# A change to a kernel

A Trainium2 kernel in raw Bass. Each change is traced through the code before it is run; then its result is given, and at the end why.

## The inputs

From the reference program:

~~~python
D_MODEL = 2048
BATCH = 1
SEQ = 256
DEPTH = 1
CHUNK = 64
N_META = 16
Q_BLOCK = 128
EPS = 1e-6
D_SSM = D_MODEL // 2
SSM_GROUP = 16
N_SSM_GROUPS = D_SSM // SSM_GROUP
SSM_STATE = 64
DT_MIN = 1e-3
DT_MAX = 1e-1
MLA_HEADS = 8
QK_NOPE = 128
QK_ROPE = 64
V_HEAD = 128
Q_LORA = 512
KV_LORA = 256
D_ATTN = MLA_HEADS * V_HEAD
ROPE_BASE = 10000.0
D_MIX = D_SSM + D_ATTN
D_IN = D_SSM + Q_LORA + KV_LORA + QK_ROPE
D_FF = 5504
CONV_W = 3
_first_inputs = first_inputs
_narrow_inputs = first_inputs
DEPTH_2 = 2
HEAD_DIM = 128
N_MIXERS = 4
HEADS_PER_MIXER = D_MODEL // HEAD_DIM // N_MIXERS
GROUP_WIDTH = HEADS_PER_MIXER * HEAD_DIM
MIX_WIDTH = N_MIXERS * GROUP_WIDTH
ROPE_THETA = 500000.0
ROPE_FRACTION = 4
NSA_KV_WIDTH = HEAD_DIM
NSA_CMP_BLOCK = 32
NSA_CMP_STRIDE = 16
NSA_CMP_HIDDEN = 256
NSA_SLC_BLOCK = 64
NSA_TOPK = 16
NSA_LOCAL_BLOCKS = 2
NSA_WINDOW = 512
DIFF_QK_DIM = HEAD_DIM // 2
D_FF_2 = 5632
CONV_WIDTH = 3
NEG_INF = -1e30
FORCE_SCORE = 1e9
def setup_inputs(seed=0):
    out = dict(first_inputs(seed))
    for name, value in second_inputs(seed + 1).items():
        if name != "x":
            out[name + "_2"] = value
    return out
def setup_inputs(seed=0):
    import zlib
    import numpy as np
    out = dict(_drawn_inputs(seed))
    spreads = {}
    factors = {'lam_re': 3.229,
     'norm_mix_pre_2': 8.0,
     'norm_mix_post_2': 8.0,
     'norm_mlp_pre_2': 8.0,
     'norm_mlp_post_2': 8.0,
     'nsa_pe_k_2': 8.0,
     'nsa_pe_v_2': 8.0,
     'nsa_cmp_k1_2': 8.0,
     'nsa_cmp_k2_2': 8.0,
     'nsa_cmp_v1_2': 8.0,
     'nsa_cmp_v2_2': 7.11,
     'fox_forget_bias_2': 8.0,
     'diff_lambda_2': 8.0,
     'diff_norm_2': 64.0,
     'mlp_conv_b_2': 28.234}
    for name, (base, spread) in spreads.items():
        noise = np.random.default_rng([zlib.crc32(name.encode()), seed]).standard_normal(out[name].shape)
        drawn = base * np.exp(spread * noise) if base else spread * noise
        out[name] = jnp.asarray(drawn.astype(out[name].dtype))
    for name, factor in factors.items():
        out[name] = (out[name] * factor).astype(out[name].dtype)
    return out
~~~

## The kernel

This version passes the check below. Parts that the changes do not touch are left out, as marked.

~~~python
import math
from contextlib import ExitStack
import concourse.bass as bass
import numpy as np
from concourse import mybir
F32 = mybir.dt.float32
F32R = mybir.dt.float32r
ALU = mybir.AluOpType
ACT = mybir.ActivationFunctionType
P = 128
D = 2048
DC = D // P
TILE = 2048
RAW = 4
EPS = 1e-6
NEG = -1e30
META, SEQ = 16, 256
# ... lines 18 to 27 left out
T2 = SEQ
FF2 = 5632
PASSES2 = (16, 14, 14)
# ... lines 31 to 36 left out
N1 = sum(TILES1.values()) + 2 * sum(PASSES1) + DC * len(PASSES1)
TILES2 = dict(a=11, cmp=9, b=12, c=12, d=12, w_out=16)
N2 = sum(TILES2.values()) + 2 * sum(PASSES2) + DC * len(PASSES2)
# ... lines 40 to 46 left out
V2 = {}
_at = 0
for _name, _n in (("mix_pre", 16), ("mix_post", 16), ("mlp_pre", 16), ("mlp_post", 16), ("diff_norm", 1),
                  ("pe_k", 32), ("pe_v", 32), ("conv0", 88), ("conv1", 88), ("conv2", 88), ("conv_b", 88),
                  ("forget", 4), ("lam", 4), ("lam_init", 1), ("one_less_init", 1)):
    V2[_name] = _at
# ... lines 53 to 74 left out
class Tile:
# ... lines 76 to 79 left out
    def slot(self, ahead=0):
        return (self.r + ahead) % RAW
# ... lines 82 to 84 left out
    at = first
# ... lines 86 to 97 left out
class Builder:
    def __init__(self, nc, ctx):
        self.nc, self.ctx = nc, ctx
        self.base = 16512
# ... lines 102 to 105 left out
    def at(self, name, shape, offset, dtype=F32):
        self.serial += 1
        return self.nc.alloc_sbuf_tensor_at(f"{name}_{self.serial}", shape, dtype, offset=self.base + offset)
R_RAW = 0
R_WHI = R_RAW + RAW * TILE * 4
R_X = R_WHI + RAW * TILE * 4
CH = T1 * 4
R_XN = R_X + 16 * CH
R_F = R_XN + 32 * CH
R_Y = R_F + 32 * CH
R_C = R_Y + 16 * CH
R_C_SIZE = NC2 * 4 + 64
R_V = R_C + (R_C_SIZE + 31) // 32 * 32
R_S = R_V + (max(NV1, NV2) * 4 + 31) // 32 * 32
R_END = 212800
def build(nc, ins, outs, dbg=None, upto=None):
    ctx = ExitStack()
    with ctx:
        b = Builder(nc, ctx)
        assert R_S + 24000 < R_END, (R_S, R_END)
# ... lines 126 to 129 left out
        w_used = sem("w_used")
        bank_free = sem("bank_free")
        stream_sems = [*w_loaded, w_hi, w_lo, w_used, bank_free]
# ... lines 133 to 137 left out
        G = [ctx.enter_context(nc.psum_tensor(f"gemm{s}", [P, 512], F32)) for s in range(RAW)]
        A = [ctx.enter_context(nc.psum_tensor(f"att{s}", [P, 512], F32)) for s in range(4)]
        stream = ins["stream"]
        class Phase:
            def __init__(self, name):
                self.name = name
            def __enter__(self):
                self.ctx = ExitStack()
                self.sems = []
                self.block = self.ctx.enter_context(nc.Block())
                return self
            def sem(self, name):
                s = nc.alloc_semaphore(f"{self.name}_{name}")
                self.sems.append(s)
                return s
            def __exit__(self, *a):
# ... lines 154 to 158 left out
                b.old_sems = self.sems
# ... lines 160 to 163 left out
        def sp_loads(sp, limit, base, total):
            last = min(limit, total)
            if last <= b.issued:
                return
            def load(t):
                if t.r >= RAW:
                    sp.wait_ge(w_used, t.n - (RAW - 1))
                row = base + t.n
                sp.dma_start(raw[:, t.slot(), :], stream[bass.ds(row, 1) if not isinstance(row, int) else slice(row, row + 1)]
                             .rearrange("o p n -> (o p) n")).then_inc(w_loaded[t.slot()], 16)
# ... lines 174 to 176 left out
        def split_hi(act, t, ahead):
            act.wait_ge(w_loaded[t.slot(ahead)], t.loaded(ahead))
            if t.r + ahead >= RAW:
                act.wait_ge(w_used, t.n + (ahead - RAW + 1))
            act.copy(whi[:, t.slot(ahead), :], raw[:, t.slot(ahead), :]).then_inc(w_hi, 1)
        def split_lo(dve, t, ahead):
            dve.wait_ge(w_hi, t.n + (ahead + 1))
            dve.tensor_tensor(wlo[:, t.slot(ahead), :], raw[:, t.slot(ahead), :],
                              whi[:, t.slot(ahead), :].bitcast(F32), ALU.subtract).then_inc(w_lo, 1)
        def product(pe, out, left, right, nk, start=True, stop=True):
            for k in range(nk):
# ... lines 188 to 190 left out
                m = pe.matmul(out, ll, rh, start=False, stop=(stop and k == nk - 1))
            return m
        def weights(t, lo, n):
            return whi[:, t.slot(), lo:lo + n], wlo[:, t.slot(), lo:lo + n]
        def gemm(name, n0, n1, base, total, pe_tile, evac, act_tile=None, sems=(), flat=False, table=None, pe_end=None, act_end=None):
            with Phase(name) as ph:
                S = {k: ph.sem(k) for k in sems}
                tail = 4 if n1 + 2 > total else 0
                head = n1 - n0 if flat else max(0, RAW - n0)
                @ph.block.sync
                def _(sp):
                    clear_old(sp)
                    sp_loads(sp, n1 + RAW, base, total)
                @ph.block.scalar
                def _(act):
# ... lines 206 to 208 left out
                    def step(t):
                        if table and (t.r - n0) % 4 == 0:
                            act.activation(unused[:, :], eps[:, :], table)
                        if t.r + 2 < total:
                            split_hi(act, t, 2)
                        if act_tile:
                            act_tile(act, t, S)
# ... lines 216 to 219 left out
                def _(dve):
# ... lines 221 to 223 left out
                    def step(t):
                        if t.r + 2 < total:
                            split_lo(dve, t, 2)
                        dve.wait_ge(w_used, t.n + 1)
                        m = evac(dve, t, S)
                        if m is None:
                            dve.sem_inc(bank_free, 1)
                        else:
                            m.then_inc(bank_free, 1)
                    tiles(dve, n0, n1, step, head, tail)
                @ph.block.tensor
                def _(pe):
                    def step(t):
                        pe.wait_ge(w_lo, t.n + 1)
                        if t.r >= RAW:
                            pe.wait_ge(bank_free, t.n - (RAW - 1))
                        pe_tile(pe, t, S).then_inc(w_used, 1)
# ... lines 241 to 246 stand in the diff
                               lambda k: (xh[:, k, :], xl[:, k, :]), nk)
            return pe_tile
        def rms_norm(name, src, gains, chunks, T, dim, hi=None, lo=None, out=None, add=None, scratch=R_S, setup=None):
            with Phase(name) as ph:
                sq = b.at("sq", [P, 4, T], scratch)
                tmp = b.at("normed", [P, 4, T], scratch + 4 * CH)
                std = b.at("std", [P, T], scratch + 8 * CH)
                rstd = b.at("rstd", [P, T], scratch + 9 * CH)
                ready = ph.sem("ready")
                squared = ph.sem("squared")
                summed = ph.sem("summed")
                rooted = ph.sem("rooted")
                inverted = ph.sem("inverted")
                scaled = ph.sem("scaled")
                high = ph.sem("high")
                low = ph.sem("low")
                low_dve = ph.sem("low_dve")
                by_dve = lambda c: c % 4 == 1
                by_pool = lambda c: sum(1 for i in range(c + 1) if not by_dve(i))
                def finish(eng, c, dve_turn):
# ... lines 267 to 271 left out
                    elif add:
                        eng.wait_ge(scaled, c + 1)
                        m = eng.tensor_tensor(add(c), add(c), tmp[:, c % 4, :], ALU.add)
# ... lines 275 to 283 left out
                def _(act):
# ... lines 285 to 291 left out
                    act.activation(std[:, :], A[0][:, 0:T], ACT.Sqrt, bias=eps[:, 0:1], scale=1.0 / dim).then_inc(rooted, 1)
                    if hi:
                        for c in range(chunks):
                            act.wait_ge(scaled, c + 1)
                            act.activation(hi(c), tmp[:, c % 4, :], ACT.Copy).then_inc(high, 1)
                @ph.block.tensor
                def _(pe):
                    for c in range(chunks):
                        pe.wait_ge(squared, c + 1)
                        pe.matmul(A[0][:, 0:T], cst("ones", 128), sq[:, c % 4, :], start=(c == 0),
# ... lines 302 to 307 left out
                def _(dve):
# ... lines 309 to 313 left out
                    for c in range(chunks):
                        if (hi or add) and c >= 4:
# ... lines 316 to 319 left out
                        dst = tmp[:, c % 4, :] if (hi or add) else out(c)
# ... lines 321 to 326 left out
        def attention(name, units, n_groups, take_out, at):
            with Phase(name) as ph:
                Sm = b.at("masked", [P, 2, T1], at)
                Pr = b.at("probs", [P, 3, T1], at + 2 * CH)
                PT = b.at("probs_t", [P, 2, 3 * 128], at + 5 * CH)
                dg = b.at("diag", [P, 2, 128], at + 5 * CH + 3072)
                st = b.at("stats", [P, 4, 4], at + 5 * CH + 3072 + 1024)
# ... lines 334 to 340 left out
                copied = ph.sem("copied")
# ... lines 342 to 355 left out
                def _(pe):
                    def scores(u):
# ... lines 358 to 361 left out
                        for j, (l, r, c0) in enumerate(prs):
                            m = pe.matmul(A[u % 2][0:x["nq"], c0:c0 + r.shape[-1]], l, r, start=(j == 0),
                                          stop=(j == len(prs) - 1), skip_group_check=True)
                        m.then_inc(scored, 1)
                    def turn(u):
                        x = units[u]
                        pe.wait_ge(diag, u + 1)
                        if u >= 2:
                            pe.wait_ge(copied, u - 1)
# ... lines 371 to 374 left out
                    def value(u):
                        x = units[u]
                        pe.wait_ge(copied, u + 1)
# ... lines 378 to 381 left out
                        for j, (k0, kn) in enumerate(x["keys"]):
                            m = pe.matmul(G[g % 2][:, 0:x["nq"]], x["values"][j], PT[0:kn, u % 2, j * 128:j * 128 + x["nq"]],
                                          start=(x["first"] and j == 0), stop=(x["last"] and j == nkt - 1))
                        m.then_inc(valued, 1)
                    for s in range(U + 3):
# ... lines 387 to 390 left out
                        if s >= 3:
                            value(s - 3)
                @ph.block.vector
                def _(dve):
                    def mask(u):
                        x = units[u]
                        nq, nk = x["nq"], x["nk"]
# ... lines 398 to 400 left out
                        dve.tensor_tensor_reduce(Sm[0:nq, u % 2, 0:nk], A[u % 2][0:nq, 0:nk], x["mask"], 1.0, -3e38,
                                                 ALU.add, ALU.max, st[0:nq, 0, u % 4:u % 4 + 1]).then_inc(masked, 1)
# ... lines 403 to 420 left out
                    def out(u):
                        g = units[u]["group"]
                        if u == ends[g]:
                            take_out["dve"](dve, g, G[g % 2], units[u], taken_hi, valued, u + 1).then_inc(taken, 1)
# ... lines 425 to 432 left out
                def _(act):
                    for s in range(U + 4):
                        if s < U:
                            x = units[s]
                            nq, nk = x["nq"], x["nk"]
# ... lines 438 to 440 left out
                            act.activation(Pr[0:nq, s % 3, 0:nk], Sm[0:nq, s % 2, 0:nk], ACT.Exp,
                                           bias=st[0:nq, 1, s % 4:s % 4 + 1],
                                           accum_out=st[0:nq, 2, s % 4:s % 4 + 1]).then_inc(expd, 1)
                        if 2 <= s < U + 2:
# ... lines 445 to 457 left out
                            for q, (kn, c, w) in enumerate(todo):
                                m = act.activation(PT[0:kn, u % 2, c:c + w], A[2 + u % 2][0:kn, c:c + w], ACT.Copy)
                            m.then_inc(copied, 1)
                        if s >= 4:
                            u = s - 4
                            g = units[u]["group"]
                            if u == ends[g] and take_out.get("act"):
                                take_out["act"](act, g, G[g % 2], units[u], valued, u + 1).then_inc(taken_hi, 1)
        def rope(name, chunks, T, rot, cos, sin, at, dests=None):
            with Phase(name) as ph:
                t0 = b.at("rope_a", [P, 2, T], at)
                t1 = b.at("rope_b", [P, 2, T], at + 2 * CH)
# ... lines 470 to 478 left out
                def _(pe):
                    for c, x in enumerate(chunks):
                        if c >= 2:
                            pe.wait_ge(by_sin, c - 1)
                        pe.matmul(A[c % 2][:, 0:T], rot, x, start=True, stop=True).then_inc(swapped, 1)
# ... lines 484 to 490 left out
                def _(dve):
                    for c, x in enumerate(chunks):
# ... lines 493 to 495 left out
                        dve.tensor_tensor(t1[:, c % 2, :], A[c % 2][:, 0:T], sin, ALU.mult).then_inc(by_sin, 1)
                        dve.wait_ge(by_sin, c + 1)
                        dve.wait_ge(by_cos, c + 1)
                        dve.tensor_tensor(dests_[c], t0[:, c % 2, :], t1[:, c % 2, :], ALU.add).then_inc(added, 1)
# ... lines 500 to 508 left out
        xT = b.at("xT", [P, DC, T1], R_X)
        xh = b.at("xh", [P, DC, T1], R_XN, F32R)
        xl = b.at("xl", [P, DC, T1], R_XN + 16 * CH, F32R)
# ... lines 512 to 518 left out
        R_LAT = R_S + 3 * 4096
        R_ATT1 = R_LAT + CH
        base = 0
        total = N1
        def load1(sp, ready):
            for k, (dst, src) in enumerate(((xT[:, :, :], ins["hT"].rearrange("p (c t) -> p c t", c=DC)),
                                            (c1[:, :], ins["const1"]), (v1[:, :], ins["vec1"]))):
                sp.dma_start(dst, src).then_inc(ready, 16)
            sp_loads(sp, RAW, base, total)
# ... lines 528 to 532 left out
        rms_norm("norm_mix", lambda c: xT[:, c, :], g1("mix"), DC, T1, D, hi=lambda c: xh[:, c, :],
                 lo=lambda c: xl[:, c, :], setup=load1)
        if upto == "norm1":
            dump([(dbg[0], xh[:, :, :].bitcast(F32)), (dbg[1], xl[:, :, :].bitcast(F32))])
# ... lines 537 to 540 left out
        def to_chunk(dst, T, scale=None):
            def evac(dve, t, S):
                return dve.tensor_scalar(dst(t.i), G[t.slot()][:, 0:T], 1.0 if scale is None else scale, None, ALU.mult)
            return evac
        def chunk_of(buf):
            return lambda i: buf[:, i, :] if isinstance(i, int) else buf[:, bass.ds(i, 1), :].rearrange("p o t -> p (o t)")
# ... lines 547 to 568 left out
        def lowrank(name, n0, count, nk, lat_hi, lat_lo, take, values=False):
            windows = (0, 128, T1 - 128)
            jobs = 6 if values else 16 // nk
            with Phase(name) as ph:
# ... lines 573 to 583 left out
                def _(dve):
                    for i in range(count):
# ... lines 586 to 589 left out
                        dve.sem_inc(bank_free, 1)
                        split_lo(dve, Tile(n0 + i, 0, n0), 2)
                @ph.block.tensor
                def _(pe):
                    for i in range(count):
# ... lines 595 to 610 left out
                        pe.sem_inc(w_used, 1)
# ... lines 612 to 626 left out
        for h in range(HEADS1):
            half = slice(64 * (h % 2), 64 * (h % 2) + 64)
            for i, (q0, nq) in enumerate(QT1):
                nk = KEYS1[i]
# ... lines 631 to 649 left out
        cnt = b.at("turns", [P, 2, STEPS * 32], R_XN + 26624 + 2304)
        BT = b.at("b_turned", [P, 2, 8, 128], R_S)
        Cw = b.at("c_weights", [P, 3, 1024], R_S + 8192)
        rot = b.at("rotations", [P, 2, STEPS, 32], R_S + 20480)
        mag = b.at("magnitude", [P, 32], R_S + 20480 + 2304)
        assert R_S + 20480 + 2304 + 128 < R_END - 64
        with Phase("s5_setup") as ph:
# ... lines 657 to 683 left out
            def _(act):
# ... lines 685 to 691 left out
                for k in range(4):
                    act.wait_ge(turned, 4 * k + 4)
                    act.activation(BT[:, k // 2, 4 * (k % 2):4 * (k % 2) + 4, :].rearrange("p c n -> p (c n)"), A[k][:, :],
                                   ACT.Copy).then_inc(bt_done, 1)
# ... lines 696 to 704 left out
            def _(dve):
# ... lines 706 to 717 left out
                link(dve.tensor_scalar(cnt[:, 0, :], ang[:, 0, :], 1 / TWO_PI, 0.25, ALU.mult, ALU.add))
                link(dve.tensor_scalar(cnt[:, 1, :], ang[:, 1, :], 1 / TWO_PI, None, ALU.mult))
                link(dve.tensor_scalar(cnt[:, :, :], cnt[:, :, :], MAGIC, None, ALU.add))
                link(dve.tensor_scalar(cnt[:, :, :], cnt[:, :, :], -MAGIC, None, ALU.add))
                for part in (PI1, PI2, PI3):
                    link(dve.scalar_tensor_tensor(out=ang[:, :, :], in0=cnt[:, :, :], scalar=-part, in1=ang[:, :, :],
                                                  op0=ALU.mult, op1=ALU.add))
                link(dve.tensor_scalar(ang[:, 0, :], ang[:, 0, :], math.pi / 2, None, ALU.add))
# ... lines 726 to 732 left out
                dve.tensor_scalar(LBR, LBR, -1.0, None, ALU.add)
                link(dve.tensor_tensor(DEN, DEN, T_A, ALU.add))
# ... lines 735 to 739 left out
                dve.tensor_tensor(FR, FR, T_A, ALU.add)
# ... lines 741 to 750 left out
                dve.tensor_tensor(bbar[:, 1, :], bbar[:, 1, :], bt_[:, 1, :], ALU.add).then_inc(bbar_done, 1)
        tab = b.at("rotation_table", [P, 2, 16, T1], R_F)
        tmp_c = b.at("table_tmp_c", [P, 16, 144], R_XN)
        tmp_s = b.at("table_tmp_s", [P, 16, 144], R_XN + 9216)
        rotated = b.at("rotated", [P, 2, 2, T1], R_XN)
        part_ = b.at("rotate_tmp", [P, 2, 4, T1], R_XN + 4 * CH)
        scanned = b.at("scanned", [P, 2, 2, T1], R_XN + 12 * CH)
        prod = b.at("products", [P, 2, 4, T1], R_XN + 16 * CH)
        def s5_table(half):
            with Phase(f"s5_table{half}") as ph:
# ... lines 761 to 765 left out
                turn = lambda a, j, w: rot[:, a, j, 16 * half:16 * half + 16].unsqueeze(2).to_broadcast([P, 16, w])
# ... lines 767 to 782 left out
                def _(pool):
                    build_part(pool, 1, sin_to, cos_to, sin_part, tmp_s, 1, 0, ALU.add)
        def s5_main(half):
            with Phase(f"s5_main{half}") as ph:
# ... lines 787 to 791 left out
                read = ph.sem("read")
                taken = ph.sem("taken")
                N = 16
                banks = [*A, G[2], G[3]]
# ... lines 796 to 801 left out
                def _(pe):
                    def feed(q):
                        c, j = divmod(16 * half + q, 4)
# ... lines 805 to 810 left out
                    def readout(q):
                        gq = 16 * half + q
# ... lines 813 to 816 left out
                        for k, w in enumerate((0, 1, 2, 2)):
                            m = pe.matmul(G[c % 2][32 * j:32 * j + 32, 0:T1], Cw[:, w, 32 * gq:32 * gq + 32],
# ... lines 819 to 837 left out
                def _(dve):
# ... lines 839 to 846 left out
                    def rotate(q):
# ... lines 848 to 850 left out
                        dve.tensor_tensor(rotated[:, q % 2, 0, :], part_[:, q % 2, 0, :], part_[:, q % 2, 1, :], ALU.add)
                        dve.tensor_tensor(rotated[:, q % 2, 1, :], part_[:, q % 2, 2, :], part_[:, q % 2, 3, :],
                                          ALU.subtract).then_inc(turned, 1)
                    def scan_(q):
# ... lines 855 to 857 left out
                        r = mag[:, 16 * half + q:16 * half + q + 1].to_broadcast([P, T1])
                        for part in range(2):
                            dve.tensor_tensor_scan(scanned[:, q % 2, part, :], r, rotated[:, q % 2, part, :], 0.0,
                                                   ALU.mult, ALU.add).then_inc(scan, 1)
                    def take(q):
                        c = (16 * half + q) // 4
                        dve.wait_ge(read, q + 1)
                        dve.scalar_tensor_tensor(out=u1[:, c, :], in0=u1[:, c, :], scalar=g1("d_skip")(c),
                                                 in1=G[c % 2][:, 0:T1], op0=ALU.mult, op1=ALU.add).then_inc(taken, 1)
# ... lines 867 to 877 left out
        for half in range(2):
            s5_table(half)
            s5_main(half)
# ... lines 881 to 883 left out
        gh = b.at("g_hi", [P, 8, T1], R_XN, F32R)
        gl = b.at("g_lo", [P, 8, T1], R_XN + 8 * CH, F32R)
        with Phase("gelu1") as ph:
# ... lines 887 to 892 left out
            def _(act):
                for c in range(8):
                    act.activation(u1[:, c, :], u1[:, c, :], ACT.Gelu_apprx_tanh).then_inc(made, 1)
                for c in range(8):
                    act.wait_ge(made, c + 1)
                    act.activation(gh[:, c, :], u1[:, c, :], ACT.Copy).then_inc(high, 1)
# ... lines 899 to 903 left out
        gate = b.at("gate", [P, 2, 2, T1], R_S)
        def glu_tile(pe, t, S):
            for e in range(2):
                bank = (G, A)[e][t.slot()]
                m = product(pe, bank[:, 0:T1], lambda k: weights(t, k * 256 + e * P, P),
                            lambda k: (gh[:, k, :], gl[:, k, :]), 8)
            return m
        def glu_act(act, t, S):
            act.wait_ge(w_used, t.n + 1)
            if t.i >= 2:
                act.wait_ge(bank_free, t.n - 1)
            for e in range(2):
                c = 2 * t.i + e
                m = act.activation(gate[:, t.i % 2, e, :], (G, A)[e][t.slot()][:, 0:T1], ACT.Sigmoid,
# ... lines 918 to 925 left out
        gemm("w_glu", n, n + 4, base, total, glu_tile, glu_evac, glu_act, sems=("gated",))
        n += 4
        fh1 = b.at("f_hi", [P, 16, T1], R_F, F32R)
        fl1 = b.at("f_lo", [P, 16, T1], R_F + 16 * CH, F32R)
        for k, gname in enumerate(("ssm", "attn")):
            rms_norm(f"norm_{gname}", lambda c: u1[:, 8 * k + c, :], g1(gname), 8, T1, 1024,
                     hi=lambda c: fh1[:, 8 * k + c, :], lo=lambda c: fl1[:, 8 * k + c, :])
        if upto == "mix":
            dump([(dbg[0], fh1[:, :, :].bitcast(F32))])
            return
        def add_chunk(buf_of, T):
            def evac(dve, t, S):
                return dve.tensor_tensor(buf_of(t.i), buf_of(t.i), G[t.slot()][:, 0:T], ALU.add)
            return evac
        x_of = chunk_of(xT)
        gemm("w_out1", n, n + 16, base, total, full_tile(fh1, fl1, T1), add_chunk(x_of, T1))
        n += 16
        rms_norm("norm_ffn1", x_of, g1("ffn"), DC, T1, D, hi=lambda c: xh[:, c, :], lo=lambda c: xl[:, c, :])
        def feed_forward(name, n, passes, T, xh, xl, fh, fl, vec, vmap, both, silu, down_evac, base, total):
            cv = b.at("conv", [P, 2, T], R_S)
# ... lines 946 to 951 stand in the diff
                col = lambda key, k: (vec[:, vmap[key] + k:vmap[key] + k + 1] if isinstance(k, int)
# ... lines 953 to 959 stand in the diff
                                             op0=ALU.mult, op1=ALU.add).then_inc(S["conv"], 1)
                    dve.wait_ge(S["conv"], done + 2)
                    return dve.scalar_tensor_tensor(out=dst[:, 2:T], in0=u[:, 0:T - 2], scalar=col("conv0", k),
                                                    in1=dst[:, 2:T], op0=ALU.mult, op1=ALU.add)
                def evac(dve, t, S, off=off):
                    odd = (t.r - n) % 2
                    jr = (t.r - n) // 2
                    j = jr + 2 * t.g if not isinstance(t.g, int) or t.g else jr
                    if not odd:
                        return convolve(dve, t, cg[:, jr % 2, :], j + off, S, j * steps)
                    if both:
                        convolve(dve, t, cv[:, jr % 2, :], j + (off + F), S, j * 4 + 2).then_inc(S["value"], 1)
                        dve.wait_ge(S["value"], j + 1)
                        val = cv[:, jr % 2, :]
                    else:
                        val = G[t.slot()][:, 0:T]
                    dve.wait_ge(S["acted"], j + 1)
                    dve.tensor_tensor(hid[:, jr % 2, :], ac[:, jr % 2, :], val, ALU.mult).then_inc(S["hid"], 1)
                    dve.wait_ge(S["hid"], j + 1)
                    f_hi, f_lo = chunk_of(fh)(j), chunk_of(fl)(j)
                    dve.tensor_scalar(f_hi, hid[:, jr % 2, :], 1.0, None, ALU.mult).then_inc(S["fhi"], 1)
# ... lines 981 to 995 stand in the diff
        n = feed_forward("ffn1", n, PASSES1, T1, xh, xl, fh1, fl1, v1, V1, False, True, lambda p: add_chunk(x_of, T1), base, total)
        assert n == N1, (n, N1)
        if upto == "ffn1":
            dump([(dbg[0], xT[:, :, :])])
            return
        rms_norm("norm_final", x_of, g1("final"), DC, T1, D, out=x_of)
        if upto == "block1":
            dump([(dbg[0], xT[:, :, :])])
            return
        c2 = b.at("const2", [P, NC2], R_C)
        v2 = b.at("vec2", [P, NV2], R_V)
        cur.update(c=c2, map=C2)
        X = lambda i: (xT[:, i, META:T1] if isinstance(i, int)
                       else xT[:, bass.ds(i, 1), META:T1].rearrange("p o t -> p (o t)"))
# ... lines 1010 to 1015 stand in the diff
        q4 = b.at("q4", [P, 4, T2], R_Y)
        k4 = b.at("k4", [P, 4, T2], R_Y + K4)
        v4 = b.at("v4", [P, 2, 512], R_Y + 2 * K4)
        qr = b.at("q_turned", [P, 4, T2], R_Y + 3 * K4)
        kvc = b.at("kv_compress", [P, 2, T1], R_Y + 2 * K4)
        kvs = b.at("kv_rest", [P, 4, T2], R_Y + K4)
        R_FREE = R_S + 10240
        small = b.at("small", [P, 2, 16], R_FREE)
        gates = b.at("gates", [P, 2, 12], R_FREE + 128)
        flog = b.at("log_forget", [P, 4, 8], R_FREE + 256)
        lamb = b.at("lambda", [P, 16], R_FREE + 384)
        kcmp = b.at("k_cmp", [P, CMPW], R_FREE + 512)
        vcmp = b.at("v_cmp", [CMPW, 128], R_FREE + 640)
        tb = b.at("blocks", [P, 512], R_FREE + 1280)
        hidg = b.at("cmp_hidden", [CMPW, 2, 256], R_FREE + 1280)
        BW = 512 + 7 * CMPW
        tbh = b.at("blocks_hi", [P, 2, BW], R_FREE + 1280 + 2048, F32R)
        tbl = b.at("blocks_lo", [P, 2, BW], R_FREE + 1280 + 2048 + 5120, F32R)
# ... lines 1034 to 1036 left out
        upright = b.at("upright", [P, 2, T2], R_S)
        def g2(name):
            return lambda c: v2[:, V2[name] + c:V2[name] + c + 1]
        def flush(sems):
            with nc.Block() as blk:
                @blk.sync
                def _(sp):
                    for s in [*b.old_sems, *sems]:
# ... lines 1045 to 1048 left out
        def layer(l, base, stop=None):
            total = N2
            b.issued = 0
            def load2(sp, ready):
                row = bass.ds(l, 1) if not isinstance(l, int) else slice(l, l + 1)
                sp.dma_start(v2[:, :], ins["vec2"][row].rearrange("o p n -> (o p) n")).then_inc(ready, 16)
                sp.dma_start(c2[:, :], ins["const2"]).then_inc(ready, 16)
                sp_loads(sp, RAW, base, total)
            load2.count = 32
            rms_norm("mix_pre", X, g2("mix_pre"), DC, T2, D, hi=lambda c: xh2[:, c, :], lo=lambda c: xl2[:, c, :],
                     setup=load2)
            n = 0
            def turning(first, jobs):
                def lay_down(dve, t, S):
# ... lines 1063 to 1065 left out
                    return dve.tensor_copy(upright[:, k % 2, :], G[t.slot()][:, 0:T2])
                def turn(pe, k, n_of, S):
                    rows = jobs[k][1]
                    pe.wait_ge(bank_free, n_of + 1)
                    if k >= 2:
                        pe.wait_ge(S["copied"], k - 1)
# ... lines 1072 to 1075 left out
                def copy_out(act, k, S):
                    dst, rows = jobs[k]
                    act.wait_ge(S["turned"], k + 1)
                    act.copy(dst, A[k % 2][:, 0:2 * rows].rearrange("p (a d) -> p a d", a=2)).then_inc(S["copied"], 1)
                return lay_down, turn, copy_out
            full = full_tile(xh2, xl2, T2)
# ... lines 1082 to 1087 left out
            def a_evac(dve, t, S):
                bank = G[t.slot()]
                if t.i < 4:
                    return dve.tensor_scalar(q4[:, t.i, :], bank[:, 0:T2], SCALE2, None, ALU.mult)
                if t.i < 6:
                    return dve.tensor_copy(kvc[:, t.i - 4, 0:T2], bank[:, 0:T2])
                if t.i < 8:
                    return dve.tensor_copy(kvs[:, t.i - 6, :], bank[:, 0:T2])
# ... lines 1096 to 1099 left out
            gemm_flat("a_proj", n, n + 11, base, total, a_pe, a_evac, a_act, sems=("turned", "copied"),
                      pe_end=lambda pe, S: turn_s(pe, 2, n + 10, S), act_end=lambda act, S: copy_s(act, 2, S))
            n += 11
            with Phase("blocks") as ph:
# ... lines 1104 to 1110 left out
                fl_ = ph.sem("fl")
# ... lines 1112 to 1129 left out
                def _(dve):
                    dve.memset(kvc[:, :, T2:T1], 0.0).then_inc(padded, 1)
# ... lines 1132 to 1136 left out
                    for a, pe_name in enumerate(("pe_k", "pe_v")):
# ... lines 1138 to 1141 left out
                        posn = v2[:, V2[pe_name]:V2[pe_name] + 32].unsqueeze(2).to_broadcast([P, 32, CMPW])
                        dve.tensor_tensor(tb[:, :].rearrange("p (j c) -> p j c", j=32), win, posn, ALU.add).then_inc(summed, 1)
# ... lines 1144 to 1149 left out
                    dve.tensor_tensor(v_(f0), small[:, :, 12:16],
                                      v2[:, V2["forget"]:V2["forget"] + 4].unsqueeze(1).to_broadcast([P, 2, 4]), ALU.add).then_inc(fx, 1)
# ... lines 1152 to 1156 left out
                    dve.tensor_tensor(f0, f1, f2, ALU.add)
                    lam = v2[:, V2["lam"]:V2["lam"] + 4].rearrange("p (a e) -> p a e", a=2)
# ... lines 1159 to 1162 left out
                    dve.tensor_tensor(lamb[:, 5:6], lamb[:, 4:5], v2[:, V2["lam_init"]:V2["lam_init"] + 1], ALU.subtract)
            def c_pe(pe, t, S):
# ... lines 1165 to 1171 left out
                if t.i < 8:
                    a, m = divmod(t.i, 4)
                    window = lambda j: slice((8 * m + j) * CMPW, (8 * m + j) * CMPW + P)
                    return product(pe, A[a][:, 0:256], lambda j: (tbh[:, a, window(j)], tbl[:, a, window(j)]),
                                   lambda j: weights(t, j * 256, 256), 8, start=(m == 0), stop=(m == 3))
                pe.wait_ge(S["hidden_lo"], 2)
                bank = G[t.slot()]
                product(pe, bank[:, 0:CMPW], lambda hc: weights(t, hc * 256, P),
                        lambda hc: (hidh[:, hc, 0:CMPW], hidl[:, hc, 0:CMPW]), 2)
                return product(pe, bank[:, 128:256], lambda hc: (hidh[:, 2 + hc, :], hidl[:, 2 + hc, :]),
                               lambda hc: weights(t, hc * 256 + P, P), 2)
            def c_act(act, t, S):
                if t.i in (3, 7):
                    a = t.i // 4
                    act.wait_ge(w_used, t.n + 1)
                    act.activation(hidg[:, a, :], A[a][0:CMPW, 0:256], ACT.Gelu_apprx_tanh).then_inc(S["hidden"], 1)
            def c_evac(dve, t, S):
# ... lines 1189 to 1196 left out
                if t.i == 8:
                    dve.tensor_copy(kcmp[:, :], G[t.slot()][:, 0:CMPW])
                    return dve.tensor_copy(vcmp[:, :], G[t.slot()][0:CMPW, 128:256])
            gemm_flat("a_cmp", n, n + 9, base, total, c_pe, c_evac, c_act, sems=("hidden", "hidden_t", "hidden_hi", "hidden_lo"))
            n += 9
            rope("a_rope", [q4[:, c, :] for c in range(4)] + [kvs[:, 0, :], kvs[:, 1, :]], T2, cst("rot_h", 128),
                 cst("cos_h", T2), cst("sin_h", T2), R_S, dests=[qr[:, c, :] for c in range(4)] + [kvs[:, 0, :], kvs[:, 1, :]])
            def into_parts(mixer):
                def act_(act, g, bank, u, valued, v):
                    act.wait_ge(valued, v)
                    return act.activation(fh2[:, 4 * mixer + u["h"], u["q0"]:u["q0"] + P], bank[:, 0:P], ACT.Copy)
                def dve_(dve, g, bank, u, taken_hi, valued, v):
                    dve.wait_ge(taken_hi, g + 1)
                    at = (slice(None), 4 * mixer + u["h"], slice(u["q0"], u["q0"] + P))
                    return dve.tensor_tensor(fl2[at], bank[:, 0:P], fh2[at].bitcast(F32), ALU.subtract)
# ... lines 1212 to 1215 left out
            for h in range(4):
                for i in range(2):
                    q = slice(i * P, (i + 1) * P)
                    nk = (i + 1) * P
                    common = dict(nq=P, h=h, q0=i * P, group=2 * h + i)
                    units.append(dict(scores=[(q4[:, h, q], kcmp[:, :], 0)], nk=CMPW,
# ... lines 1222 to 1224 left out
                    for j in range(2):
                        vals = kvs[:, 2 + j, :].rearrange("p (a d) -> p a d", a=2)
                        units.append(dict(scores=[(qr[:, h, q], kvs[:, j, 0:nk], 0)], nk=nk, mask=causal(i),
# ... lines 1228 to 1230 left out
            attention("a_attn", units, 8, into_parts(0), R_S)
# ... lines 1232 to 1234 left out
            def qkv(name, n, scale):
                def pe_tile(pe, t, S):
                    if t.i >= 9:
                        turn_v(pe, t.i - 9, t.n - 1, S)
                    return full(pe, t, S)
                def evac(dve, t, S):
                    bank = G[t.slot()]
                    if t.i < 4:
                        return dve.tensor_scalar(q4[:, t.i, :], bank[:, 0:T2], scale, None, ALU.mult)
                    if t.i < 8:
                        return dve.tensor_copy(k4[:, t.i - 4, :], bank[:, 0:T2])
                    return lay_v(dve, t, S)
                def act_tile(act, t, S):
                    if t.i >= 9:
                        copy_v(act, t.i - 9, S)
                gemm_flat(name, n, n + 12, base, total, pe_tile, evac, act_tile, sems=("turned", "copied"),
# ... lines 1251 to 1257 left out
            for h in range(4):
                for i in range(2):
                    q = slice(i * P, (i + 1) * P)
                    nk = (i + 1) * P
                    scores = [(q4[:, h, q], k4[:, h, 0:nk], 0)]
                    for k in range(i + 1):
                        scores.append((flog[:, 0, 4 * k + h:4 * k + h + 1].to_broadcast([P, P]),
                                       cst("tri_le", 256)[:, 0:nk - k * P], k * P))
                    units.append(dict(scores=scores, nq=P, nk=nk, mask=causal(i), keys=key_tiles(i),
                                      values=[v4[:, k, h * P:(h + 1) * P] for k in range(i + 1)], factor=None,
                                      group=len(units), first=True, last=True, h=h, q0=i * P))
            attention("c_attn", units, 8, into_parts(2), R_S)
            qkv("d_proj", n, SCALE_DIFF)
            n += 12
            rope("d_rope", [q4[:, c, :] for c in range(4)] + [k4[:, c, :] for c in range(4)], T2, cst("rot_d", 128),
                 cst("cos_d", T2), cst("sin_d", T2), R_S)
            units = []
            for h in range(4):
                for i in range(2):
                    nk = (i + 1) * P
                    for j in range(2):
                        half = slice(64 * j, 64 * j + 64)
                        units.append(dict(scores=[(q4[half, h, i * P:(i + 1) * P], k4[half, h, 0:nk], 0)], nq=P, nk=nk,
# ... lines 1281 to 1287 left out
            attention("d_attn", units, 8, dict(dve=out_d), R_S)
            with Phase("d_norm") as ph:
# ... lines 1290 to 1298 left out
                def _(act):
# ... lines 1300 to 1302 left out
                        act.activation(sq[:, 512 * k:512 * k + 512], A[k][:, :], ACT.Sqrt, bias=eps[:, 0:1],
                                       scale=1.0 / 128).then_inc(rooted, 1)
                    act.wait_ge(chain, 3)
                    act.activation(fh2[:, o12, :], qr[:, :, :], ACT.Copy).then_inc(high, 1)
                @ph.block.tensor
                def _(pe):
                    pe.wait_ge(squared, 1)
                    for k in range(2):
                        pe.matmul(A[k][:, :], cst("ones", 128), sq[:, 512 * k:512 * k + 512], start=True, stop=True).then_inc(summed, 1)
                @ph.block.vector
                def _(dve):
                    dve.tensor_tensor(gain, g2("diff_norm")(0), v2[:, V2["one_less_init"]:V2["one_less_init"] + 1],
                                      ALU.mult).then_inc(chain, 1)
                    dve.wait_ge(rooted, 2)
                    dve.reciprocal(sq, sq).then_inc(chain, 1)
                    dve.wait_ge(chain, 2)
                    dve.scalar_tensor_tensor(out=od, in0=od, scalar=gain, in1=sq, op0=ALU.mult, op1=ALU.mult).then_inc(chain, 1)
                    dve.wait_ge(high, 1)
# ... lines 1321 to 1326 stand in the diff
            n += 16
            rms_norm("mix_post", lambda c: y2[:, c, :], g2("mix_post"), DC, T2, D, add=X)
# ... lines 1329 to 1336 stand in the diff
            return gemm(*a, **k, flat=True)
        def stick(name, into):
            W = 384
            with Phase(name) as ph:
                B0 = R_S
                ab = b.at("abs_z", [P, 2, W], B0)
                sp_ = b.at("softplus", [P, 2, W], B0 + 3072)
                zm = b.at("z_masked", [P, 2, W], B0 + 6144)
                scored, absd, logd, plus, masked, zmd, summed, arg, weighed, valued, high, taken = (
                    ph.sem(k) for k in ("scored", "absd", "logd", "plus", "masked", "zmd", "summed", "arg", "weighed",
                                        "valued", "high", "taken"))
                H = 4
                @ph.block.sync
                def _(sp):
                    clear_old(sp)
                @ph.block.tensor
                def _(pe):
                    def scores(h):
# ... lines 1355 to 1358 left out
                        pe.matmul(bank[:, 256:W], k4[:, h, P:T2], q4[:, h, P:T2], start=True, stop=True).then_inc(scored, 1)
                    def sums(h):
# ... lines 1361 to 1365 left out
                        pe.matmul(bank[:, 0:256], cst("tri_ge", P), s[:, 0:256], start=True, stop=False, skip_group_check=True)
                        pe.matmul(bank[:, 128:256], cst("ones", P), s[:, 256:W], start=False, stop=True, skip_group_check=True)
                        pe.matmul(bank[:, 256:W], cst("tri_ge", P), s[:, 256:W], start=True, stop=True).then_inc(summed, 1)
                    def value(h):
# ... lines 1370 to 1372 left out
                        bank = G[h % 2]
                        pe.matmul(bank[:, 0:256], v4[:, 0, h * P:(h + 1) * P], zm[:, h % 2, 0:256], start=True, stop=False,
                                  skip_group_check=True)
                        pe.matmul(bank[:, 128:256], v4[:, 1, h * P:(h + 1) * P], zm[:, h % 2, 256:W], start=False, stop=True,
                                  skip_group_check=True).then_inc(valued, 1)
                    scores(0)
                    for h in range(H):
# ... lines 1380 to 1382 left out
                        value(h)
                @ph.block.scalar
                def _(act):
# ... lines 1386 to 1396 left out
                    def weigh(h):
# ... lines 1398 to 1400 left out
                        act.activation(fh2[:, 4 * into + h, :], G[h % 2][:, 0:T2], ACT.Copy).then_inc(high, 1)
# ... lines 1402 to 1407 left out
                def _(dve):
                    def soft(h):
# ... lines 1410 to 1414 left out
                        dve.scalar_tensor_tensor(out=s, in0=z, scalar=0.0, in1=ab[:, h % 2, :], op0=ALU.max, op1=ALU.add).then_inc(plus, 1)
# ... lines 1416 to 1419 left out
                        dve.tensor_tensor(zm[:, h % 2, :], z, cst("past_neg", W), ALU.add).then_inc(zmd, 1)
                    def finish(h):
# ... lines 1422 to 1425 left out
                        dve.tensor_tensor(fl2[:, 4 * into + h, :], G[h % 2][:, 0:T2], fh2[:, 4 * into + h, :].bitcast(F32),
# ... lines 1427 to 1437 left out
        else:
            stop = upto
            layer(0, N1, stop)
            if stop == "a":
                dump([(dbg[0], fh2[:, 0:4, :].bitcast(F32))])
            elif stop == "mixers":
                dump([(dbg[0], fh2[:, :, :].bitcast(F32))])
# ... lines 1445 to 1459 left out
def _cols(w, first, count, width=P, nk=DC):
    rows = [k * P for k in range(nk)]
    return [_pack(w, rows, slice(first + width * c, first + width * (c + 1))) for c in range(count)]
def _ffn(up, down, half, passes):
    out, off = [], 0
    for np_ in passes:
        for j in range(off, off + np_):
            out += _cols(up, j * P, 1) + _cols(up, half + j * P, 1)
        for c in range(DC):
            out.append(_pack(down, [(off + k) * P for k in range(np_)], slice(c * P, c * P + P)))
        off += np_
    return out
def _vec(a):
    return a.reshape(-1, P).T
def lay_out(x):
# ... lines 1475 to 1477 left out
    first += [_pack(np.concatenate([w[:, 1792:1856]] * 2, axis=1), [k * P for k in range(DC)], slice(0, P))]
# ... lines 1479 to 1489 left out
    for l in range(LAYERS):
# ... lines 1491 to 1501 left out
        for at in (1292, 2828, 4368):
            t += _cols(w, at, 12)
        t += _cols(x["w_out_2"][l], 0, 16)
        t += _ffn(x["mlp_w_up_2"][l], x["mlp_w_down_2"][l], FF2, PASSES2)
# ... lines 1506 to 1509 left out
    out = {"stream": stream, "hT": np.ascontiguousarray(h.T.reshape(DC, P, T1).transpose(1, 0, 2)).reshape(P, DC * T1)}
# ... lines 1511 to 1514 left out
    s5 = [x[k][0].reshape(PAIRS, P).T for k in ("lam_re", "lam_im")]
    s5.append(np.repeat(x["log_dt"][0].reshape(PAIRS, 2), 64, axis=1).T)
# ... lines 1517 to 1524 left out
    for l in range(LAYERS):
        v = [_vec(x[f"norm_{k}_2"][l]) for k in ("mix_pre", "mix_post", "mlp_pre", "mlp_post")]
        v.append(_vec(x["diff_norm_2"][l]))
        v += [x[f"nsa_pe_{k}_2"][l].T for k in "kv"]
# ... lines 1529 to 1531 left out
        lam[0:64] = x["diff_lambda_2"][l].T
# ... lines 1533 to 1540 left out
def _swap(block, half):
    r = np.zeros((P, P), np.float32)
    for b0 in range(0, P, block):
        for i in range(half):
            r[b0 + i + half, b0 + i] = -1.0
            r[b0 + i, b0 + i + half] = 1.0
    return r
def _tables(positions, inv, block):
    ang = (positions[:, None].astype(np.float32) * inv[None, :].astype(np.float32)).astype(np.float32)
    cos, sin = np.ones((P, len(positions)), np.float32), np.zeros((P, len(positions)), np.float32)
    half = len(inv)
    for b0 in range(0, P, block):
        for k in (0, half):
            cos[b0 + k:b0 + k + half] = np.cos(ang).T
            sin[b0 + k:b0 + k + half] = np.sin(ang).T
    return cos, sin
def constants():
# ... lines 1558 to 1564 left out
    for (q0, nq), nk in list(zip(QT1, KEYS1))[:2]:
        m = np.zeros((P, nk), f)
        m[:nq] = np.where(chunk[None, :nk] <= chunk[q0:q0 + nq, None], 0, NEG)
# ... lines 1568 to 1570 left out
    pos = np.arange(T2)
# ... lines 1572 to 1589 left out
_SHAPES = dict(stream=(N1 + LAYERS * N2, P, TILE), hT=(P, DC * T1), vec1=(P, NV1), s5=(P, 96 + 4096),
               vec2=(LAYERS, P, NV2), const1=(P, NC1), const2=(P, NC2))
def kernel(**inputs):
# ... lines 1593 to 1601 left out
    out = nc.dram_tensor("out_0_dram", (P, DC, T2), F32, kind="ExternalOutput").ap()
# ... lines 1603 to 1605 left out
    return got.transpose(2, 1, 0).reshape(1, T2, D)
~~~

## The check

Each version is built for the chip and then run in the instruction-level simulator with its race detector on. The run must end, and the outputs must be finite and agree with the reference within bounds. A version can fail by a data race, a semaphore race, a deadlock, NaN or inf, wrong values, a read of memory that it has not written, or a refusal by the build. The simulator fills memory that was never written with NaN and refuses most reads of bytes that still belong to an earlier tile.

## Change 1, to the kernel above

~~~diff
--- before.py
+++ after.py
@@ -241,6 +241,15 @@
                     tiles(pe, n0, n1, step, head, tail)
                     if pe_end:
                         pe_end(pe, S)
+        def pair_tile(pair, T, nk=DC):
+            def pe_tile(pe, t, S):
+                both = G[t.slot()][:, :].rearrange("p (a t) -> p a t", a=2)
+                for k in range(nk):
+                    wh, wl = weights(t, k * P, P)
+                    pe.matmul(both, wh, pair[:, :, k, :], start=(k == 0), stop=False, skip_group_check=True)
+                    m = pe.matmul(G[t.slot()][:, 0:T], wl, pair[:, 0, k, :], start=False, stop=(k == nk - 1), skip_group_check=True)
+                return m
+            return pe_tile
         def full_tile(xh, xl, T, nk=DC):
             def pe_tile(pe, t, S):
                 return product(pe, G[t.slot()][:, 0:T], lambda k: weights(t, k * P, P),
@@ -946,6 +955,7 @@
             cg = b.at("conv_gate", [P, 2, T], R_S + 2 * CH)
             ac = b.at("acted", [P, 2, T], R_S + 4 * CH)
             hid = b.at("hidden", [P, 2, T], R_S + 6 * CH)
+            whole = b.at("u_whole", [P, 2, T], R_S + 8 * CH) if both else None
             F = sum(passes)
             off = 0
             for p, np_ in enumerate(passes):
@@ -953,7 +963,13 @@
                                       else vec[:, bass.ds(k + vmap[key], 1)])
                 steps = 4 if both else 2
                 def convolve(dve, t, dst, k, S, done):
-                    u = G[t.slot()]
+                    if both:
+                        u = whole[:, (t.r - n) % 2, :]
+                        dve.wait_ge(S["copied"], t.i + 1)
+                        dve.tensor_tensor(u, G[t.slot()][:, 0:T], u, ALU.add).then_inc(S["whole"], 1)
+                        dve.wait_ge(S["whole"], t.i + 1)
+                    else:
+                        u = G[t.slot()]
                     dve.tensor_scalar(dst, u[:, 0:T], col("conv2", k), col("conv_b", k), ALU.mult, ALU.add).then_inc(S["conv"], 1)
                     dve.wait_ge(S["conv"], done + 1)
                     dve.scalar_tensor_tensor(out=dst[:, 1:T], in0=u[:, 0:T - 1], scalar=col("conv1", k), in1=dst[:, 1:T],
@@ -981,15 +997,21 @@
                     dve.wait_ge(S["fhi"], j + 1)
                     return dve.tensor_tensor(f_lo, hid[:, jr % 2, :], f_hi.bitcast(F32), ALU.subtract)
                 def act_tile(act, t, S):
+                    if both:
+                        act.wait_ge(w_used, t.n + 1)
+                        if t.r - n >= 2:
+                            act.wait_ge(bank_free, t.n - 1)
+                        act.activation(whole[:, (t.r - n) % 2, :], G[t.slot()][:, T:2 * T], ACT.Copy).then_inc(S["copied"], 1)
                     if (t.r - n) % 2 == 0:
                         return
                     jr = (t.r - n) // 2
                     act.wait_ge(bank_free, t.n)
                     act.activation(ac[:, jr % 2, :], cg[:, jr % 2, :], ACT.Silu if silu else ACT.Gelu_apprx_tanh).then_inc(S["acted"], 1)
-                gemm(f"{name}_up{p}", n, n + 2 * np_, base, total, full_tile(xh, xl, T), evac, act_tile,
-                     sems=("conv", "acted", "hid", "fhi", "value"), table=ACT.Silu if silu else ACT.Gelu_apprx_tanh)
+                gemm(f"{name}_up{p}", n, n + 2 * np_, base, total, pair_tile(xh, T) if both else full_tile(xh, xl, T), evac, act_tile,
+                     sems=("conv", "acted", "hid", "fhi", "value", "copied", "whole"), table=ACT.Silu if silu else ACT.Gelu_apprx_tanh)
                 n += 2 * np_
-                gemm(f"{name}_down{p}", n, n + DC, base, total, full_tile(fh, fl, T, np_), down_evac(p))
+                gemm(f"{name}_down{p}", n, n + DC, base, total, pair_tile(fp2, T, np_) if both else full_tile(fh, fl, T, np_), down_evac(p),
+                     sems=("half",) if both else ())
                 n += DC
                 off += np_
             return n
@@ -1010,6 +1032,8 @@
         xh2 = b.at("xh2", [P, DC, T2], R_XN, F32R)
         xl2 = b.at("xl2", [P, DC, T2], R_XN + DC * T2 * 4, F32R)
         fh2 = b.at("f_hi2", [P, DC, T2], R_F, F32R)
+        xp2 = b.at("x_pair2", [P, 2, DC, T2], R_XN, F32R)
+        fp2 = b.at("f_pair2", [P, 2, DC, T2], R_F, F32R)
         fl2 = b.at("f_lo2", [P, DC, T2], R_F + DC * T2 * 4, F32R)
         y2 = b.at("y2", [P, DC, T2], R_Y)
         K4 = 4096
@@ -1321,6 +1345,16 @@
                     dve.tensor_tensor(fl2[:, o12, :], qr[:, :, :], fh2[:, o12, :].bitcast(F32), ALU.subtract)
             if stop == "mixers":
                 return
+            def set_whole(dve, t, S):
+                y = chunk_of(y2)(t.i)
+                dve.tensor_copy(y, G[t.slot()][:, 0:T2]).then_inc(S["half"], 1)
+                dve.wait_ge(S["half"], t.i + 1)
+                return dve.tensor_tensor(y, y, G[t.slot()][:, T2:2 * T2], ALU.add)
+            def add_whole(dve, t, S):
+                y = chunk_of(y2)(t.i)
+                dve.tensor_tensor(y, y, G[t.slot()][:, 0:T2], ALU.add).then_inc(S["half"], 1)
+                dve.wait_ge(S["half"], t.i + 1)
+                return dve.tensor_tensor(y, y, G[t.slot()][:, T2:2 * T2], ALU.add)
             def set_chunk(dve, t, S):
                 return dve.tensor_scalar(chunk_of(y2)(t.i), G[t.slot()][:, 0:T2], 1.0, None, ALU.mult)
             gemm("w_out2", n, n + 16, base, total, full_tile(fh2, fl2, T2), set_chunk)
@@ -1329,8 +1363,8 @@
             if stop == "xa":
                 return
             rms_norm("mlp_pre", X, g2("mlp_pre"), DC, T2, D, hi=lambda c: xh2[:, c, :], lo=lambda c: xl2[:, c, :])
-            n = feed_forward("ffn2", n, PASSES2, T2, xh2, xl2, fh2, fl2, v2, V2, True, False,
-                             lambda p: set_chunk if p == 0 else add_chunk(chunk_of(y2), T2), base, total)
+            n = feed_forward("ffn2", n, PASSES2, T2, xp2, None, fh2, fl2, v2, V2, True, False,
+                             lambda p: set_whole if p == 0 else add_whole, base, total)
             assert n == N2, (n, N2)
             rms_norm("mlp_post", lambda c: y2[:, c, :], g2("mlp_post"), DC, T2, D, add=X)
         def gemm_flat(*a, **k):
~~~

### Trace

**Step 1. The hunks, in order.**
- `pair_tile` is new. A product of 512 columns goes into `G[t.slot()]`, then a low-weight product into columns 0:T.
- `feed_forward` adds `whole` at `R_S + 8 * CH`, [P, 2, T] fp32, when `both`.
- `convolve` waits on `copied`, adds the bank's first half to `whole`, increments and waits on `whole`, and reads `whole` instead of PSUM.
- `act_tile` copies bank columns T:2T into `whole[:, (t.r - n) % 2, :]` and increments `copied`.
- The two gemm calls select `pair_tile`. Semaphores `copied`, `whole` and `half` are added.
- `xp2` and `fp2` are new names over `xh2`/`xl2` and `f_hi2`/`f_lo2`.
- `set_whole` and `add_whole` are new evacuators for the down product. The ffn2 call passes `xp2`, `None` and these evacuators.

**Step 2. Does the paired operand name the right bytes?** `xp2` is [P, 2, 16, 256] at `R_XN`. Its second half starts at 16\*256\*4 = 16384 bytes, exactly where `xl2` starts. `fp2` and `fl2` match in the same way at `R_F`. The norm writes `xh2` and `xl2` before the up phase, and the up evacuator writes `f_hi` and `f_lo` before the down phase. Chunks 0..13 suffice for the passes of 14, since nk = `np_`. The names agree byte for byte.

**Step 3. Is the matmul legal, and are its flags right?** The output is 2\*256 = 512 fp32 columns, one bank of 2 KiB. The Trainium skill's PSUM page states that limit, and says that the starting matmul clears the written-bits of the whole bank. At k = 0 the wide product starts and sets all 512 columns. The low product then adds to 0:256, and k = 1..15 add to both halves. Columns 0:256 hold hi\*hi + lo\*hi and columns 256:512 hold hi\*lo. The final `stop` covers only 0:256, with `skip_group_check=True`. The attention scores already end on a narrower range than they began with (`c0 = 128`), under the same flag. The sum is complete once the halves are added.

**Step 4. Space.** `whole` occupies 8704..10752 bytes past `R_S`, below the 24000 asserted. It overlaps `small`, `gates` and `flog`, which start at 10240. Those serve the mixers, and `rms_norm` scratch already reaches 10\*1088 = 10880. Nothing in ffn2 reads them.

**Step 5. The bank between ACT and DVE in the up phase.** ACT waits `w_used >= t.n + 1` and reads columns T:2T. DVE waits `copied >= t.i + 1` before it reads columns 0:T. One increment comes per tile, so these two reads of one bank are ordered. PE reuses the bank after `bank_free >= t.n - 3`, which follows DVE's last operation on tile n-4, itself after that tile's `copied`. No bank collision appears.

**Step 6. The down evacuators.** `set_whole` copies, increments `half`, waits for `t.i + 1`, then adds the other half. Each instruction has one PSUM input, and the wait covers the same-engine read after write. `add_whole` does the same. The bank is released by the last add.

**Step 7. Deadlock?** ACT at tile n needs PE's tile n. That needs `w_lo >= n + 1`, sent by DVE at the start of step n-2, and the evacuation of tile n-4. DVE reaches step n-2 after evacuating n-3, whose `copied` and `acted` ACT issued earlier. For an odd tile ACT then waits `bank_free >= n`, the evacuation of n-1, whose copy is already done. No cycle.

**Step 8. Who protects `whole` when ACT overwrites it?** There are two slots, so the copy for tile n must follow DVE's reads for tile n-2, meaning `bank_free >= n - 1`. The guard is `if t.r - n >= 2: act.wait_ge(bank_free, t.n - 1)`. What values does `t.r - n` take? The body of `tiles` is left out. The printed code gives `j = jr + 2 * t.g` with `jr = (t.r - n) // 2`, `head = max(0, RAW - n0)`, which is 0 here, and branches for a non-int `t.g`. So `t.r` is the static position in a group of four and `t.g` the trip. With 32 tiles, `t.r - n` is 0, 1, 2, 3 on every trip, while `t.n` grows by 4 per trip. The guard is therefore emitted only at positions 2 and 3, and is missing at positions 0 and 1 on every later trip too.

**Step 9. Position 0, second trip (local tile 4).** The copy overwrites slot 0, last read by DVE for tile 2. In local numbers, ACT at tile 3 already executed `act.wait_ge(bank_free, t.n)`, that is >= 3, so tiles 0..2 are evacuated. The older wait closes this case.

**Step 10. Position 1, second trip (local tile 5).** The copy overwrites slot 1, last read by DVE for tile 3, so `bank_free >= 4` is needed.
- ACT's latest `bank_free` wait was at tile 3, >= 3: tiles 0..2 only. Tile 4 is even, returns early and has no guard.
- `split_hi` for tiles 6 and 7 waits only on `w_loaded` and `w_used`.
- `w_used >= 6` means PE finished tile 5. PE had waited `bank_free >= 2`, covering tiles 0 and 1, and `w_lo >= 6`.
- `w_lo >= 6` comes from DVE's `split_lo` of tile 5, which stands at the start of DVE's step 3, before `evac` of tile 3.

No chain reaches DVE's reads of `whole[:, 1, :]` for tile 3. The in-place add of that tile also writes the same bytes. PE may well take longer than DVE on typical timing, but no semaphore holds the order. Position 1 of each later trip repeats it.

**Step 11. Does ACT's later wait help?** At tile 5 `act.wait_ge(bank_free, t.n)` stands after the copy, so it comes too late for that copy. Position 3 (tile 7) does carry the guard, >= 6, which covers tile 5.

**Step 12. Remaining places.** `copied` and `whole` are waited at `t.i + 1`, one increment each per tile from one engine, so no semaphore race shows. ffn1 keeps its old path.

**Step 13. Weighing.** Values would probably be right on usual timing, and the build has no visible objection. The forecast is a data race on `whole` slot 1, between ACT's copy for the second tile of a later group and DVE's accesses for the tile two before. It rests on the static `t.r`, inferred from the formula for `j` because `tiles` is not printed.

Verdict before the run: it fails with a data race (chance of passing: 17 in 100).

### Result

The version read memory that it had not written, or went out of bounds.

~~~text
RuntimeError: Attempt to read data for sbuf tensor x_pair2_88_8227 (id: 93) accessed memory that's potentially conflicting with
  - xh2_85_8224 (line 108, 
~~~

## Trying a fix

The message, cut after its first conflict, says a read through `x_pair2` meets bytes belonging to `xh2`. Change 1 gave one area several allocations: `xh2` and `xl2` at `R_XN`, then `xp2` over both 16384-byte halves. `rms_norm` "mlp_pre" writes through the old names; `pair_tile` reads `pair[:, :, k, :]` through the new one, which nothing writes. Step 2 compared addresses, not owners. `fp2` over `fh2` and `fl2` repeats the slip in the down phase.

Repair needs one allocation per pair, with both halves as views, so writes and reads share an owner. Copying into the pair would add work.

Separately, the guard missing in step 10 stands behind this fault: `t.r - n >= 2` tests a position inside the group, so the wait is made unconditional.

~~~diff
--- before.py
+++ after.py
@@ -1000,6 +1000,5 @@
                     if both:
                         act.wait_ge(w_used, t.n + 1)
-                        if t.r - n >= 2:
-                            act.wait_ge(bank_free, t.n - 1)
+                        act.wait_ge(bank_free, t.n - 1)
                         act.activation(whole[:, (t.r - n) % 2, :], G[t.slot()][:, T:2 * T], ACT.Copy).then_inc(S["copied"], 1)
                     if (t.r - n) % 2 == 0:
@@ -1030,10 +1029,8 @@
         X = lambda i: (xT[:, i, META:T1] if isinstance(i, int)
                        else xT[:, bass.ds(i, 1), META:T1].rearrange("p o t -> p (o t)"))
-        xh2 = b.at("xh2", [P, DC, T2], R_XN, F32R)
-        xl2 = b.at("xl2", [P, DC, T2], R_XN + DC * T2 * 4, F32R)
-        fh2 = b.at("f_hi2", [P, DC, T2], R_F, F32R)
         xp2 = b.at("x_pair2", [P, 2, DC, T2], R_XN, F32R)
         fp2 = b.at("f_pair2", [P, 2, DC, T2], R_F, F32R)
-        fl2 = b.at("f_lo2", [P, DC, T2], R_F + DC * T2 * 4, F32R)
+        xh2, xl2 = xp2[:, 0, :, :], xp2[:, 1, :, :]
+        fh2, fl2 = fp2[:, 0, :, :], fp2[:, 1, :, :]
         y2 = b.at("y2", [P, DC, T2], R_Y)
         K4 = 4096
~~~

Every write and read of a pair now goes through one tensor at unchanged addresses. The unconditional wait orders each copy after the evacuation two tiles earlier. On the first two tiles `bank_free` already stands at `n`, so it cannot block, and later it needs only tiles whose `copied` and `acted` were issued. The main risk is slicing a view again, with `bass.ds` in `chunk_of`, or a left-out line that needs a tensor. A pass is likely. Chance of passing: 77 in 100.

The patched version passed the check.

The run confirms that one tensor per pair, with the halves as views, passes; it was not run on a chip. For the reported fault this changes owners, not addresses or data, so that part of the patch only quiets the check. The unconditional `bank_free` wait adds the order missing in step 10, but no run tested it alone, and its reading of `t.r` rests on the left-out body of `tiles`. The wide product stays; the wait adds order only at position 1 of later trips, since position 0 already had it (step 9).

## Why change 1 failed

The rule that decides is in the check's text: most reads are refused while their bytes still belong to an earlier tile. Ownership goes by tensor, and each `b.at` call makes a new one. Before the change the products read each half through the name that had written it. On a chip the aliased names would reach the intended bytes (not run), since no address differs.

The second fault, likely but not shown by a run, has its own rule: one compute engine may overwrite a slot that another reads only where a wait, a chain of waits or a barrier puts the write after the last reader. That order is needed on a chip too.

The trace in hindsight. Step 2 went wrong: it closed with "The names agree byte for byte" and took equal addresses as enough. The printed `return self.nc.alloc_sbuf_tensor_at(...)` with a fresh serial shows separate tensors, and no line writes through `xp2`; both were visible before the run.

Step 4 missed that `lamb`, at 10624, is overlapped too. This does not change its conclusion.

The race of steps 8 to 10 on `whole` slot 1 remains likely for change 1, though no run showed it, and rests on a static `t.r`. The forecast ranked the race as the first failure, but the ownership fault is certain at the first `xp2` read, before any second trip.

To carry over. When a change reads live bytes through a second `b.at` name, check that the data is written through that same tensor or a view of it; matching offsets do not satisfy this checker.
